# First expert pass over the second token half: tokens become stationary, weights load in four-chunk slabs, GELUs run per group, and the spill is laid out by token

A Trainium2 kernel in raw Bass, reviewed for correctness before it was run.

## The reference

~~~python
import jax, jax.numpy as jnp
from jax import lax
import numpy as np
D_MODEL = 1024
BATCH = 1
SEQ = 512
DEPTH = 1
D_MIX = D_MODEL
CONV_CH = D_MIX // 2
CONV_GROUPS = 8
CONV_K = 3
ATT_HEADS = 8
ATT_W = D_MIX - CONV_CH
HEAD_DIM = ATT_W // ATT_HEADS
Q_BLOCK = 128
PROJ_COLS = 3 * CONV_CH + 3 * ATT_W + ATT_HEADS
PEER_HEADS = 8
N_KEYS = 128
N_EXPERTS = N_KEYS * N_KEYS
PEER_TOPK = 16
D_KEY = 256
TOKEN_CHUNK = 128
EPS = 1e-6
kernel_name = "hymba_conv_fox_peer_adaln_block"
def rms_norm(x, g):
    xf = x.astype(jnp.float32)
    y = xf * lax.rsqrt(jnp.mean(xf * xf, axis=-1, keepdims=True) + EPS)
    return (y * g.astype(jnp.float32)).astype(x.dtype)
def modulate(h, shift, scale):
    return h * (1 + scale[:, None, :]) + shift[:, None, :]
def short_gated_conv(conv_b, conv_c, conv_h, conv_w):
    z = conv_c * conv_h
    kern = conv_w.reshape(CONV_K, 1, CONV_CH)
    zc = lax.conv_general_dilated(z, kern, window_strides=(1,), padding=[(CONV_K - 1, 0)],
                                  dimension_numbers=('NWC', 'WIO', 'NWC'),
                                  feature_group_count=CONV_CH)
    return conv_b * zc
def forgetting_attention(q, k, v, log_f):
    _, S_, _, hd = q.shape
    Ft = jnp.cumsum(log_f, axis=1).transpose(0, 2, 1)
    scale = hd ** -0.5
    outs = []
    for i in range(S_ // Q_BLOCK):
        st = i * Q_BLOCK
        en = st + Q_BLOCK
        logits = jnp.einsum('bqhd,bkhd->bhqk', q[:, st:en], k[:, :en]) * scale
        bias = Ft[:, :, st:en, None] - Ft[:, :, None, :en]
        mask = jnp.arange(en)[None, :] <= jnp.arange(st, en)[:, None]
        logits = jnp.where(mask, logits + bias, -jnp.inf)
        p = jax.nn.softmax(logits, axis=-1)
        outs.append(jnp.einsum('bhqk,bkhd->bqhd', p, v[:, :en]))
    return jnp.concatenate(outs, axis=1)
def peer_ffn(h, w_q, sk1, sk2, eu, ev):
    B_, S_, D = h.shape
    q = (h @ w_q).astype(jnp.float32).reshape(B_, S_, PEER_HEADS, 2, D_KEY // 2)
    s1 = jnp.einsum('bshd,nd->bshn', q[..., 0, :], sk1.astype(jnp.float32))
    s2 = jnp.einsum('bshd,nd->bshn', q[..., 1, :], sk2.astype(jnp.float32))
    v1, i1 = lax.top_k(s1, PEER_TOPK)
    v2, i2 = lax.top_k(s2, PEER_TOPK)
    cand_s = (v1[..., :, None] + v2[..., None, :]).reshape(B_, S_, PEER_HEADS, PEER_TOPK * PEER_TOPK)
    cand_i = (i1[..., :, None] * N_KEYS + i2[..., None, :]).reshape(B_, S_, PEER_HEADS, PEER_TOPK * PEER_TOPK)
    top_s, pos = lax.top_k(cand_s, PEER_TOPK)
    eidx = jnp.take_along_axis(cand_i, pos, axis=-1)
    g = jax.nn.softmax(top_s, axis=-1)
    n_chunks = (B_ * S_) // TOKEN_CHUNK
    hc = h.reshape(n_chunks, TOKEN_CHUNK, D)
    ic = eidx.reshape(n_chunks, TOKEN_CHUNK, PEER_HEADS * PEER_TOPK)
    gc = g.reshape(n_chunks, TOKEN_CHUNK, PEER_HEADS * PEER_TOPK)
    def chunk(args):
        ht, it, gt = args
        u = eu[it]
        a = jax.nn.gelu(jnp.einsum('ckd,cd->ck', u, ht).astype(jnp.float32), approximate=False) * gt
        return jnp.einsum('ck,ckd->cd', a.astype(ht.dtype), ev[it])
    out = lax.map(chunk, (hc, ic, gc))
    return out.reshape(B_, S_, D)
def setup_inputs(seed: int = 0) -> dict:
    key = jax.random.key(seed)
    ks = jax.random.split(key, 17)
    nrm = jax.random.normal
    f32 = jnp.float32
    return {
        "x": nrm(ks[0], (BATCH, SEQ, D_MODEL), f32),
        "c": nrm(ks[1], (BATCH, D_MODEL), f32),
        "w_ada": nrm(ks[2], (DEPTH, D_MODEL, 6 * D_MODEL), f32) * (0.5 * D_MODEL ** -0.5),
        "b_ada": 0.01 * nrm(ks[3], (DEPTH, 6 * D_MODEL), f32),
        "norm1_g": 1.0 + 0.02 * nrm(ks[4], (DEPTH, D_MODEL), f32),
        "w_in": nrm(ks[5], (DEPTH, D_MODEL, PROJ_COLS), f32) * D_MODEL ** -0.5,
        "b_fgate": jax.random.uniform(ks[6], (DEPTH, ATT_HEADS), f32, 1.0, 4.0),
        "conv_w": nrm(ks[7], (DEPTH, CONV_K, CONV_CH), f32) * CONV_K ** -0.5,
        "q_norm_g": 1.0 + 0.02 * nrm(ks[8], (DEPTH, HEAD_DIM), f32),
        "k_norm_g": 1.0 + 0.02 * nrm(ks[9], (DEPTH, HEAD_DIM), f32),
        "w_out": nrm(ks[10], (DEPTH, D_MIX, D_MODEL), f32) * D_MIX ** -0.5,
        "norm2_g": 1.0 + 0.02 * nrm(ks[11], (DEPTH, D_MODEL), f32),
        "w_peer_q": nrm(ks[12], (DEPTH, D_MODEL, PEER_HEADS * D_KEY), f32) * D_MODEL ** -0.5,
        "sub_keys_1": nrm(ks[13], (DEPTH, N_KEYS, D_KEY // 2), f32) * (D_KEY // 2) ** -0.5,
        "sub_keys_2": nrm(ks[14], (DEPTH, N_KEYS, D_KEY // 2), f32) * (D_KEY // 2) ** -0.5,
        "expert_u": nrm(ks[15], (DEPTH, N_EXPERTS, D_MODEL), f32) * D_MODEL ** -0.5,
        "expert_v": nrm(ks[16], (DEPTH, N_EXPERTS, D_MODEL), f32) * 0.5,
    }
def reference(x, c, w_ada, b_ada, norm1_g, w_in, b_fgate, conv_w, q_norm_g, k_norm_g,
              w_out, norm2_g, w_peer_q, sub_keys_1, sub_keys_2, expert_u, expert_v):
    B_, S_, _ = x.shape
    cuts = [CONV_CH, 2 * CONV_CH, 3 * CONV_CH, 3 * CONV_CH + ATT_W,
            3 * CONV_CH + 2 * ATT_W, 3 * CONV_CH + 3 * ATT_W]
    for l in range(DEPTH):
        mod = jax.nn.silu(c) @ w_ada[l] + b_ada[l]
        sh1, sc1, g1, sh2, sc2, g2 = jnp.split(mod, 6, axis=-1)
        h = modulate(rms_norm(x, norm1_g[l]), sh1, sc1)
        p = h @ w_in[l]
        cb, cc, ch, q, k, v, fg = jnp.split(p, cuts, axis=-1)
        y_conv = short_gated_conv(cb, cc, ch, conv_w[l])
        q = rms_norm(q.reshape(B_, S_, ATT_HEADS, HEAD_DIM), q_norm_g[l]).astype(jnp.float32)
        k = rms_norm(k.reshape(B_, S_, ATT_HEADS, HEAD_DIM), k_norm_g[l]).astype(jnp.float32)
        v = v.reshape(B_, S_, ATT_HEADS, HEAD_DIM).astype(jnp.float32)
        log_f = jax.nn.log_sigmoid((fg + b_fgate[l]).astype(jnp.float32))
        y_att = forgetting_attention(q, k, v, log_f).reshape(B_, S_, ATT_W).astype(x.dtype)
        y = jnp.concatenate([y_conv, y_att], axis=-1) @ w_out[l]
        x = x + g1[:, None, :] * y
        h2 = modulate(rms_norm(x, norm2_g[l]), sh2, sc2)
        y2 = peer_ffn(h2, w_peer_q[l], sub_keys_1[l], sub_keys_2[l], expert_u[l], expert_v[l])
        x = x + g2[:, None, :] * y2
    return x
_drawn_inputs = setup_inputs
def setup_inputs(seed=0):
    import zlib
    import numpy as np
    out = dict(_drawn_inputs(seed))
    spreads = {}
    factors = {'b_ada': 3.659,
     'norm1_g': 4.715,
     'q_norm_g': 64.0,
     'k_norm_g': 64.0,
     'norm2_g': 39.632,
     'b_fgate': 16.799}
    for name, (base, spread) in spreads.items():
        noise = np.random.default_rng([zlib.crc32(name.encode()), seed]).standard_normal(out[name].shape)
        drawn = base * np.exp(spread * noise) if base else spread * noise
        out[name] = __import__('jax').numpy.asarray(drawn.astype(out[name].dtype))
    for name, factor in factors.items():
        out[name] = (out[name] * factor).astype(out[name].dtype)
    return out
~~~

## The kernel before

This version passed the check below.

Parts that the change does not touch are left out, as marked.

~~~python
from contextlib import ExitStack
import concourse.bass as bass
from concourse import mybir
F32 = mybir.dt.float32
F32R = mybir.dt.float32r
BF16 = mybir.dt.bfloat16
U32 = mybir.dt.uint32
ALU = mybir.AluOpType
ACT = mybir.ActivationFunctionType
AX = mybir.AxisListType
P = 128
D = 1024
T = 512
DK = D // P
TT = T // P
HEADS = 8
HD = 64
CT = 4
TOPK = 16
NK = 128
PH = 8
EPS = 1e-6
LOWEST = -3.0e38
MASKED = -1.0e30
RING = 4
LINE = 1024
AREA = 107 * 1024 + 256
C_V, C_Q, C_CONV, C_OUT, C_PEER, C_U, C_E = 0, 4, 12, 24, 32, 48, 176
ADA = 48
LATE_PARTS = (2, 4, 5, 3)
HEAD_TILES = (2, 2, 4, 2, 2, 4, 2, 2)
OUT_TILES = (2, 2, 2, 2, 2, 1, 1, 0)
ADA_RING = 2
ADA_SUMMED = (7, 8)
TOK_GROUP = 8
TOK_BLOCK = 32
GROUP = 4
HALF = T // 2
PAIR = TT // 2
ROWS = 8
SPLIT = D // 2
COEFS = 4
COEF_RING = 8
BEHIND = 5
POOL_LO = 2
PAIRED = 2
U_A2, U_T, U_B, U_C = 31, 33, 36, 100
BODY_CHUNKS = 16
BODY_GROUPS = 8
GROUPS = HALF // TOK_GROUP
BLOCKS = HALF // TOK_BLOCK
TAKE_GROUPS = 8
SCORE_RING = 3
DECAY_RING = 4
SM_C, SM_BADA, SM_G1, SM_G2, SM_CW, SM_GQ, SM_GK, SM_BF = 0, 8, 56, 64, 72, 84, 85, 86
SM_N = SM_BF + 1
def build(nc, x_t, small, w_fg, sub_keys, w_ada, w_front, out_t):
    gelu_dram = nc.dram_tensor("gelu_spill", (NK, P, HALF), F32).ap()
    decay_dram = nc.dram_tensor("decay_rows", (HEADS, T), F32).ap()
    gate_dram = nc.dram_tensor("gate_spill", (NK // GROUP, P, BLOCKS, GROUP * TOK_BLOCK), F32).ap()
    with ExitStack() as ctx:
        def sb(name, shape, dt):
            return ctx.enter_context(nc.sbuf_tensor(name, shape, dt))
        def sem(name):
            return ctx.enter_context(nc.semaphore(name))
        mod = sb("mod", [P, ADA], F32)
        stat = sb("stat", [P, 2, 4, TT], F32)
# ... lines 68 to 147 left out
        pos_ab = at("pos_ab", 100, [P, 2, PH * TOPK], U32)
        pos_of = at("pos_of", 101, [P, 2, PH * TOPK], BF16)
        esum = at("esum", 101.5, [P, 2, TT * PH], F32)
        gout = at("gout", 0, [P, RING, HALF], F32)
        same_key = at("same_key", 18, [P, 2, TOK_GROUP, NK], BF16)
        onehot = at("onehot", 38, [P, 2, TOK_GROUP, 3 * NK], F32R)
        gblock = at("gblock", 62, [P, 2, NK * TOK_BLOCK], F32)
        values_in = at("values_in", 62, [P, RING, D], F32)
        gates = at("gates", 78, [P, 2, BLOCKS, GROUP * TOK_BLOCK], F32)
        prod = at("prod", 4, [P, RING, HALF], F32)
        value = at("value", 22, [P, PAIRED, D - SPLIT], F32)
        value_hi = at("value_hi", 26, [P, PAIRED, SPLIT], F32R)
        value_lo = at("value_lo", 14, [P, PAIRED, SPLIT], F32R)
        phi = at("phi", 18, [P, PAIRED, HALF], F32R)
        plo = at("plo", 20, [P, PAIRED, HALF], F32R)
        rows = [at(f"rows{m}", 30 + 4 * m, [P, D], F32) for m in range(ROWS)]
        acc = at("acc", 86, [P, PAIR, D], F32)
        coef = at("coef", 94, [P, PAIR, P], F32)
        gate_of = at("gate_of", 95, [P, PAIR, P], F32)
        expert = at("expert", 102, [P, 3, HALF], F32)
        row_at = at("row_at", 105, [P, HALF], U32)
        coef_at = at("coef_at", 106, [P, HALF], U32)
        token = sb("token", [P, PAIR], F32)
        zero = sb("zero", [P, 1], F32)
        ps = ctx.enter_context(nc.psum_tensor("ps", [P, 8, 512], F32))
        second_v = ps[:, 4, 0:PH * TOPK].rearrange("p (h b) -> p h b", b=TOPK)
        index_of = ps[:, 4, PH * TOPK:3 * PH * TOPK].rearrange("p (k a h) -> p k a h", k=2, h=PH)
        tok = ps[:, 5, 0:4 * TAKE_GROUPS * TOK_GROUP].rearrange("p (m n) -> p m n", m=4)
        BANK = D // 2
        sums = [ps[:, 4:6, :].rearrange("p b n -> p (b n)"), ps[:, 7, :]]
        u_again = ps[:, 6, 0:HALF]
        raw_loaded = [sem(f"raw_loaded{s}") for s in range(RING)]
        hi_ready = sem("hi_ready")
        lo_ready = sem("lo_ready")
# ... lines 182 to 242 left out
        scores_taken = sem("scores_taken")
        scores_ranked = sem("scores_ranked")
        topk_done = sem("topk_done")
        gate_exp = sem("gate_exp")
        gates_ready = sem("gates_ready")
        slots_done = sem("slots_done")
        slots_taken = sem("slots_taken")
        gate_hi_ready = sem("gate_hi_ready")
        gelu_done = sem("gelu_done")
        gelu_stored = [sem(f"gelu_stored{s}") for s in range(RING)]
        onehot_ready = sem("onehot_ready")
        scat_done = sem("scat_done")
        scat_hi_taken = sem("scat_hi_taken")
        scat_added = sem("scat_added")
        gate_stored = [sem(f"gate_stored{b}") for b in range(2)]
        gate_in = [sem(f"gate_in{b}") for b in range(2)]
        values_loaded = [sem(f"values_loaded{s}") for s in range(RING)]
        values_ready = sem("values_ready")
        value_hi_ready = sem("value_hi_ready")
# ... lines 262 to 276 left out
        QK_BANKS = (0, 1, 2, 7)
# ... lines 278 to 304 left out
            both = ps[:, 2 * half:2 * half + 2, :].rearrange("p b (t n) -> p (b t) n", n=2 * NK)
            return both[:, :, part * NK:(part + 1) * NK].rearrange("p t n -> p n t")
        block = ctx.enter_context(nc.Block())
        @block.sync
        def _(sp):
            def load(c, slot, lo_before):
                if lo_before is not None:
                    sp.wait_ge(lo_ready, lo_before)
                sp.dma_start(raw[:, slot, :], w_front[c]).then_inc(raw_loaded[slot], 16)
            def load_again(e, s):
                if isinstance(e, int) and e < POOL_LO + RING:
                    sp.wait_ge(lo_ready, C_E + e - RING + 1)
                else:
                    sp.wait_ge(u_lo_ready, e - (POOL_LO + RING - 1))
                sp.dma_start(raw[:, s % RING, :], w_front[C_U + e]).then_inc(raw_loaded[s % RING], 16)
            def values_load(e, s):
                if not isinstance(e, int) or e >= RING:
                    sp.wait_ge(values_ready, e - (RING - 1))
                    sp.wait_ge(value_lo_ready, e - (RING - 1))
                sp.dma_start(values_in[:, s % RING, :], w_front[C_E + e]).then_inc(values_loaded[s % RING], 16)
            def load_front(c):
                load(c, c % RING, c - RING + 1 if c >= RING else None)
# ... lines 327 to 368 left out
                    ada_load(a)
                for n in step_chunks(h):
                    load_front(C_CONV + n + RING)
                for a in tiles[ADA_RING:]:
                    ada_load(a)
            for j in range(DK):
                for a in out_tiles(j):
                    ada_load(a)
                load_front(C_OUT + RING + j)
            for c in range(C_OUT + RING + DK, C_U + 7):
                load_front(c)
            def u_step(e, q, s, again=None):
                if again is None:
                    load(C_U + 7 + e, (s + 3) % RING, C_U + 4 + e)
                elif again < 6:
                    load_again(again, again)
                sp.wait_ge(gelu_done, e + 3)
                sp.dma_start(gelu_dram[e], gout[:, s, :]).then_inc(gelu_stored[s], 16)
            def gate_store(b, buf):
                sp.wait_ge(scat_added, 8 * b + 10)
                sp.dma_start(gate_dram.rearrange("g p b n -> b p g n")[b],
                             gblock[:, buf, :].rearrange("p (g n) -> p g n", n=GROUP * TOK_BLOCK))\
                  .then_inc(gate_stored[buf], 16)
            with sp.Fori(0, U_B // RING) as i:
                for s in range(RING):
                    u_step(i * RING + s, i, s)
            with sp.Fori(0, (U_C - U_B) // BODY_CHUNKS) as i:
# ... lines 396 to 402 left out
            for e in range(U_C, NK):
                u_step(e, e // RING, e % RING, again=e - (NK - 7) if e >= NK - 7 else None)
                if e == U_C + 10:
# ... lines 406 to 409 left out
                    for f in range(RING):
                        values_load(f, f)
            def v_step(e, s, chunk=True, values=True, group=None):
                if chunk:
                    load_again(e + 6, s + 6)
# ... lines 415 to 433 left out
        def _(pool):
# ... lines 435 to 441 left out
            g.iota(iota_key[:, :], [[1, NK]], base=0, channel_multiplier=0,
                   allow_small_or_imprecise_dtypes=True).then_inc(consts, 1)
            g.iota(iota_slot[:, :], [[1, TOPK]], base=0, channel_multiplier=0,
                   allow_small_or_imprecise_dtypes=True).then_inc(consts, 1)
            pool.wait_ge(consts, 8)
            g.affine_select(out=ident[:, :], in_=ident[:, :], compare_op=ALU.not_equal, fill=1.0, base=0,
                            pattern=[[-1, P]], channel_multiplier=1).then_inc(consts, 1)
# ... lines 449 to 452 left out
            for b in range(P // HD):
                part = slice(b * HD, (b + 1) * HD)
                pool.wait_ge(consts, 11 + b)
                g.memset(head_ones[part, part], 1.0).then_inc(consts, 1)
            def lo_part(c, s):
                pool.wait_ge(hi_ready, c + 1)
                g.tensor_tensor(wlo[:, s, :], raw[:, s, :], whi[:, s, :].bitcast(F32), ALU.subtract)\
                 .then_inc(lo_ready, 1)
            pool.wait_ge(consts, 13)
            g.iota(token[:, :], [[P, PAIR]], base=0, channel_multiplier=1,
                   allow_small_or_imprecise_dtypes=True).then_inc(token_ready, 1)
            pool.wait_ge(token_ready, 1)
            for c in range(RING):
                lo_part(c, c)
                if c < DK // 4:
                    for k in (2 * c, 2 * c + 1):
                        pool.wait_ge(ahi_ready, k + 1)
                        g.tensor_tensor(alo[:, k, :], hfull[:, k % 2, :], ahi[:, k, :].bitcast(F32), ALU.subtract)\
                         .then_inc(alo_first_ready, 1)
            for c in range(RING, 2 * RING):
                lo_part(c, c % RING)
            pool.wait_ge(ada1_done, 2)
            pool.wait_ge(ahi_ready, DK // 2)
            pool.wait_ge(lo_ready, 2 * RING)
            for h in range(HEADS):
                other = slice((1 - h % 2) * HD, (2 - h % 2) * HD)
                if h >= 1:
                    pool.wait_ge(zeros_ready, h)
                g.memset(q_of[h][other, :], 0.0).then_inc(zeros_ready, 1)
            pool.wait_ge(zeros_ready, HEADS)
            with pool.Fori(2, C_E // RING) as i:
                for s in range(RING):
                    lo_part(i * RING + s, s)
            def fetch_row(m):
                n, t, slot = m // PAIR, m % PAIR, m % ROWS
                if m >= ROWS:
                    pool.wait_ge(row_added, m - ROWS + 1)
                g.indirect_dma_start(rows[slot][:, :], None, w_front.rearrange("c p n -> (c p) n"),
                                     bass.IndirectOffsetOnAxis(row_at[:, t * P + n:t * P + n + 1], 0))\
                 .then_inc(row_in[slot], 16)
            def fetch_coef(m):
                n, t = m // PAIR, m % PAIR
                g.indirect_dma_start(coef[:, t, n:n + 1], None,
                                     gelu_dram.rearrange("e p (t o) -> (e p t) o", o=1),
                                     bass.IndirectOffsetOnAxis(coef_at[:, t * P + n:t * P + n + 1], 0))\
                 .then_inc(coef_in[n // COEFS % COEF_RING], 16)
            for e in range(POOL_LO):
                lo_part(C_E + e, e)
            pool.wait_ge(places_ready, 1)
            for m in range(ROWS):
                fetch_row(m)
            for s in range(RING):
                pool.wait_ge(gelu_stored[s], 16 * (NK // RING + 1))
            ahead = 4 * COEFS
            for m in range(ahead):
                fetch_coef(m)
            for m in range(ROWS, PAIR * NK):
                fetch_row(m)
                k = m - ROWS + ahead
                if k < PAIR * NK:
                    fetch_coef(k)
        @block.scalar
        def _(act):
            a = nc.scalar
            def split(c, slot, loads, used):
                act.wait_ge(raw_loaded[slot], 16 * loads)
                if used is not None:
                    act.wait_ge(chunk_used, used)
                a.activation(whi[:, slot, :], raw[:, slot, :], ACT.Copy).then_inc(hi_ready, 1)
            def split_front(c):
                split(c, c % RING, c // RING + 1, c - RING + 1 if c >= RING else None)
            act.sem_inc(gelu_done, 2)
            act.sem_inc(scat_added, 2)
            for s in range(RING):
                act.sem_inc(gelu_stored[s], 16)
            for b in range(2):
                act.sem_inc(gate_stored[b], 16)
            act.wait_ge(small_in, 16)
            a.activation(silu[:, 0, :], sm[:, SM_C:SM_C + DK], ACT.Exp, scale=-1.0).then_inc(exp_c, 1)
            def square(out, k):
                a.activation(out, xt[:, k, :], ACT.Square).then_inc(sq_ready, 1)
            def norm_root(n, out, bank):
                act.wait_ge(ss_ready, n + 1)
                a.activation(out, ps[:, bank, :], ACT.Sqrt, bias=eps[:, :], scale=1.0 / D).then_inc(std_ready, 1)
            def modulated_hi(n, k, part):
                act.wait_ge(hraw_ready, n * DK + k + 1)
                if n == 0 and k < DK // 2:
# ... lines 540 to 543 left out
                    act.wait_ge(hfull_ready, k + 1)
                    a.activation(ahi[:, k, :], hfull[:, k % 2, :], ACT.Copy).then_inc(ahi_ready, 1)
                    return
                a.activation(ahi[:, k, :], (hraw, hraw2)[n][:, k % 2, :], ACT.Identity, bias=sh(part, k)).then_inc(ahi_ready, 1)
            act.wait_ge(eps_ready, 1)
            a.activation(root_scratch[:, :], eps[:, :], ACT.Sqrt)
# ... lines 550 to 565 left out
            for c in range(C_V + 1, C_Q):
                split_front(c + 3)
            act.wait_ge(chunk_used, C_Q)
            for t in range(TT):
                a.activation(vt[:, t, :], ps[:, t, :], ACT.Copy).then_inc(v_taken, 1)
# ... lines 571 to 580 left out
            for i in range(2 * CT):
                split_front(C_Q + i + 3)
                act.wait_ge(chunk_used, C_Q + i + 1)
                if i >= 2:
                    act.wait_ge(qsq_lo_ready, i - 1)
# ... lines 586 to 592 left out
            def conv_part(n):
                act.wait_ge(chunk_used, C_CONV + n + 1)
                i = n // 3
                if n % 3 == 0:
# ... lines 597 to 646 left out
            for c in range(2 * PH):
                split_front(C_PEER + c + 3)
                act.wait_ge(chunk_used, C_PEER + c + 1)
                if c >= 2:
                    act.wait_ge(scores_done, c - 1)
                a.activation(pq[:, c % 2, :], ps[:, c % 2, :], ACT.Copy).then_inc(pq_taken, 1)
                if c >= 1:
                    scores_take(c - 1)
            scores_take(2 * PH - 1)
            def u_step(e, q, s):
                split(None, (s + 3) % RING, q + (C_U // RING + 1 + (s >= 1)), e + C_U)
                act.wait_ge(chunk_used, e + (C_U + 1))
                act.wait_ge(gelu_stored[s], 16 * (q + 1))
                a.activation(gout[:, s, :], ps[:, 6 + s % 2, 0:HALF], ACT.Gelu).then_inc(gelu_done, 1)
            with act.Fori(0, U_A2 // RING) as i:
                for s in range(RING):
                    u_step(i * RING + s, i, s)
            def weights_exp(pair):
                act.wait_ge(topk_done, pair + 1)
                some = slice(pair * HALF, (pair + 1) * HALF)
                a.activation(picked[:, 2, some], picked[:, 2, some], ACT.Exp).then_inc(gate_exp, 1)
            for e in range(U_A2 // RING * RING, U_B):
                u_step(e, e // RING, e % RING)
# ... lines 670 to 688 left out
            def again_split(e, q, s):
                act.wait_ge(raw_loaded[s], 16 * (q + (C_E // RING + 1)))
                if isinstance(e, int) and e < PAIRED:
                    act.wait_ge(chunk_used, C_E + e - RING + 1)
                else:
                    act.wait_ge(chunk_used, e + (C_E - PAIRED + 1))
                a.activation(whi[:, s % PAIRED, :], raw[:, s, :], ACT.Copy).then_inc(hi_ready, 1)
            def value_take(e, q, s):
                act.wait_ge(values_loaded[s], 16 * (q + 1))
                if not isinstance(e, int) or e >= PAIRED:
                    act.wait_ge(values_used, e - (PAIRED - 1))
                a.activation(value_hi[:, s % PAIRED, :], values_in[:, s, 0:SPLIT], ACT.Copy).then_inc(value_hi_ready, 1)
                a.activation(value[:, s % PAIRED, :], values_in[:, s, SPLIT:D], ACT.Copy).then_inc(values_ready, 1)
            def prod_hi(e, s):
                act.wait_ge(prod_ready, e + 1)
                a.activation(phi[:, s % PAIRED, :], prod[:, s % PAIRED, :], ACT.Copy).then_inc(phi_ready, 1)
            def u_last(e):
                act.wait_ge(chunk_used, e + (C_U + 1))
                act.wait_ge(gelu_stored[e % RING], 16 * (e // RING + 1))
                a.activation(gout[:, e % RING, :], ps[:, 6 + e % 2, 0:HALF], ACT.Gelu).then_inc(gelu_done, 1)
            def v_step(e, q, s, chunk=True, take=True):
                act.wait_ge(chunk_used, e + (C_E + 1))
                if not isinstance(e, int) or e >= RING:
                    act.wait_ge(prod_ready, e - (RING - 1))
                else:
                    act.wait_ge(gelu_stored[s], 16 * (NK // RING + 1))
                a.activation(gout[:, s, :], u_again, ACT.Gelu).then_inc(gelu_done, 1)
                if chunk:
                    again_split(e + PAIRED, q + (s + PAIRED) // RING, (s + PAIRED) % RING)
                prod_hi(e, s)
                if take:
                    value_take(e + 1, q + (s + 1) // RING, (s + 1) % RING)
            u_step(NK - RING, NK // RING - 1, 0)
            for e in range(NK - RING + 1, NK):
                if e < NK - 1:
                    again_split(e - (NK - RING + 1), 0, e - (NK - RING + 1))
                u_last(e)
            value_take(0, 0, 0)
            for e in range(RING):
                v_step(e, 0, e)
                if e == 1:
                    weights_exp(1)
            with act.Fori(1, NK // RING - 1) as i:
                for s in range(RING):
                    v_step(i * RING + s, i, s)
            for e in range(NK - RING, NK):
                v_step(e, e // RING, e % RING, chunk=e + PAIRED < NK, take=e + 1 < NK)
        @block.vector
        def _(dve):
# ... lines 738 to 745 left out
            dve.drain()
            v.tensor_tensor(silu[:, 0, :], sm[:, SM_C:SM_C + DK], silu[:, 2, :], ALU.mult).then_inc(silu_ready, 1)
            def add_square(k):
                dve.wait_ge(sq_ready, DK + k + 1)
                if k == 0:
                    v.tensor_copy(sqsum[:, :], sq2[:, 0, :]).then_inc(sq_added, 1)
                else:
                    dve.drain()
                    v.tensor_tensor(sqsum[:, :], sqsum[:, :], sq2[:, k % 2, :], ALU.add).then_inc(sq_added, 1)
            def norm_reciprocal(n):
                dve.wait_ge(std_ready, n + 1)
                v.reciprocal((rstd, rstd2)[n][:, :], (std[:, 0, :], std2[:, :])[n])
            def make_hraw(n, k):
# ... lines 759 to 762 left out
                v.scalar_tensor_tensor((hraw, hraw2)[n][:, k % 2, :], xt[:, k, :], gs[:, n, k:k + 1],
                                       (rstd, rstd2)[n][:, :],
                                       ALU.mult, ALU.mult).then_inc(hraw_ready, 1)
            def make_alo(n, k, part):
                dve.wait_ge(ahi_ready, n * DK + k + 1)
                v.scalar_tensor_tensor(alo[:, k, :], (hraw, hraw2)[n][:, k % 2, :], sh(part, k),
                                       ahi[:, k, :].bitcast(F32),
                                       ALU.add, ALU.subtract).then_inc(alo_ready, 1)
            def modulated(n, part, first, beyond):
                for k in range(first, beyond + 1):
# ... lines 773 to 783 left out
            def take_mod(n, done, bank=7):
                first = LATE_PARTS[n] * DK
                dve.wait_ge(adasum_done, done)
                v.tensor_tensor(mod[:, first:first + DK], ps[:, bank, first:first + DK],
                                sm[:, SM_BADA + first:SM_BADA + first + DK], ALU.add).then_inc(mod_ready, 1)
            def first_ada(half, k):
                dve.wait_ge(ada1_in[half * DK + k], 16)
# ... lines 791 to 793 left out
            def first_mod(half):
# ... lines 795 to 797 left out
                v.tensor_tensor(columns(mod[:, 0:2 * DK]), columns(ps[:, 7, 0:2 * DK]),
                                columns(sm[:, SM_BADA:SM_BADA + 2 * DK]), ALU.add).then_inc(mod_ready, 1)
                dve.drain()
                k0 = half * DK // 2
# ... lines 802 to 836 left out
            def head_normed(i):
# ... lines 838 to 841 left out
                if i >= CT:
                    v.scalar_tensor_tensor(kn[:, i % CT, :], ps[:, QK_BANKS[i % 4], :], sm[:, SM_GK:SM_GK + 1], rstd[:, :],
                                           ALU.mult, ALU.mult).then_inc(qk_ready, 1)
                    return
                for b in range(2):
# ... lines 847 to 959 left out
            v.tensor_copy(slot_of[:, :, :], iota_slot[:, :].unsqueeze(2).to_broadcast([P, TOPK, PH * TOPK]))
            def pick_experts(t, last=False):
                values = top_v[:, t, :, :].rearrange("p (h s) a -> p h s a", s=2)
                v.tensor_copy(second_v, values[:, :, 1, :])
# ... lines 964 to 1035 left out
            def make_onehots(g, s):
# ... lines 1037 to 1045 left out
                v.tensor_tensor(o[:, :, NK:2 * NK], same, hi, ALU.mult)
                v.tensor_tensor(o[:, :, 2 * NK:3 * NK], same, lo, ALU.mult).then_inc(onehot_ready, 1)
            def add_lo(g, s):
                for half in range(2):
                    dve.wait_ge(scat_hi_taken, g * 2 + (half + 1))
                    v.tensor_tensor(group_gates(s, half), group_gates(s, half), group_sums(1, half), ALU.add)\
                     .then_inc(scat_added, 1)
            def scatter_steps(i, final=False):
                for s in range(TAKE_GROUPS):
                    if s + 1 < TAKE_GROUPS:
# ... lines 1056 to 1065 left out
            scatter_steps(takes - 1, final=True)
            dve.wait_ge(scat_done, 4 + 2 * GROUPS)
            pick_experts(2)
            pick_experts(3, last=True)
            fetched = [picked[:, k, HALF:T] for k in range(3)]
            dve.wait_ge(token_ready, 1)
            v.scalar_tensor_tensor(expert[:, 0, :], fetched[0], float(NK), fetched[1], ALU.mult, ALU.add)
            dve.drain()
            v.tensor_scalar(expert[:, 1, :], expert[:, 0, :], float(C_E * P), None, ALU.add)
            for t in range(PAIR):
                some = slice(t * P, (t + 1) * P)
                v.tensor_scalar(expert[:, 2, some], expert[:, 0, some], float(HALF), token[:, t:t + 1], ALU.mult, ALU.add)
            dve.drain()
            v.tensor_copy(row_at[:, :], expert[:, 1, :])
            v.tensor_copy(coef_at[:, :], expert[:, 2, :]).then_inc(places_ready, 1)
            def make_prod(e):
                g, s = e // GROUP, e % GROUP
                dve.wait_ge(gelu_done, NK + 3 + e)
                if s == 0:
                    dve.wait_ge(gate_in[g % 2], 16 * (g // 2 + 1))
                if e >= PAIRED:
                    dve.wait_ge(values_used, e - PAIRED + 1)
                v.tensor_tensor(prod[:, e % PAIRED, :].rearrange("p (b t) -> p b t", t=TOK_BLOCK),
                                gout[:, e % RING, :].rearrange("p (b t) -> p b t", t=TOK_BLOCK),
                                gates[:, g % 2, :, s * TOK_BLOCK:(s + 1) * TOK_BLOCK], ALU.mult).then_inc(prod_ready, 1)
            def again_lo(e):
                dve.wait_ge(hi_ready, C_E + e + 1)
                v.tensor_tensor(wlo[:, e % PAIRED, :], raw[:, e % RING, :], whi[:, e % PAIRED, :].bitcast(F32),
                                ALU.subtract).then_inc(u_lo_ready, 1)
            def scale_coefs(b):
                dve.wait_ge(coef_in[b % COEF_RING], 16 * PAIR * COEFS * (b // COEF_RING + 1))
                some = slice(b * COEFS, (b + 1) * COEFS)
                v.tensor_tensor(coef[:, :, some], coef[:, :, some], gate_of[:, :, some], ALU.mult)
# ... lines 1099 to 1141 left out
            for n, j in enumerate((4, 5, 6, 7, 0, 1, 2, 3)):
                dve.wait_ge(out_done, n // 2 + 1)
                for f in range(2):
                    total = ps[:, 4 * f + j // 2, j % 2 * HALF:(j % 2 + 1) * HALF]
                    x_j = xt[:, j, f * HALF:(f + 1) * HALF]
                    v.scalar_tensor_tensor(x_j, total, sh(5, j), x_j, ALU.mult, ALU.add).then_inc(out_ready, 1)
        @block.tensor
        def _(pe):
            mm = nc.tensor.matmul
            pe.sem_inc(scat_done, 4)
            def column(k):
                return slice(k * P, (k + 1) * P)
            def product(out, pairs):
                for n, ((shi, slo), (mhi, mlo)) in enumerate(pairs):
                    mm(out, shi, mhi, start=n == 0, stop=False)
                    mm(out, shi, mlo, start=False, stop=False)
                    last = mm(out, slo, mhi, start=False, stop=n == len(pairs) - 1)
                return last
            def weights(slot, k):
                return whi[:, slot, column(k)], wlo[:, slot, column(k)]
            def project(c, out, hi, lo):
                pe.wait_ge(lo_ready, c + 1)
                product(out, [(weights(c % RING, k), (hi[:, k, :], lo[:, k, :])) for k in range(DK)])\
                    .then_inc(chunk_used, 1)
            def project_as_ready(chunks, outs, hi, lo, waits):
                for n, (k, hi_wait, lo_wait) in enumerate(waits):
                    def lo_product(c, out):
                        last = mm(out, weights(c % RING, k)[0], lo[:, k, :], start=False, stop=n == DK - 1)
                        if n == DK - 1:
                            last.then_inc(chunk_used, 1)
                    pe.wait_ge(*(lo_wait if n else hi_wait))
                    for c, out in zip(chunks, outs):
                        if n == 0:
                            pe.wait_ge(lo_ready, c + 1)
                        wh, wl = weights(c % RING, k)
                        mm(out, wh, hi[:, k, :], start=n == 0, stop=False)
# ... lines 1178 to 1215 left out
            for c in range(C_V, C_Q):
                pe.wait_ge(lo_ready, c + 1)
                for half in range(2):
# ... lines 1219 to 1227 left out
                    for t in range(TT):
                        last = mm(ps[:, t, :], alo[:, k, column(t)], wh, start=False, stop=k == DK - 1)
                last.then_inc(chunk_used, 1)
            pe.wait_ge(wfg_lo_ready, 1)
            product(ps[:, 5, :], [((wfg_hi[:, column(k)], wfg_lo[:, column(k)]), (ahi[:, k, :], alo[:, k, :]))
                                  for k in range(DK)]).then_inc(fg_done, 1)
            def head_squares(i):
                pe.wait_ge(qsq_lo_ready, i + 1)
                out = ps[:, 3 + i % 2, :]
                mm(out, head_ones_r[:, :], qsq_hi[:, i % 2, :], start=True, stop=False)
                mm(out, head_ones_r[:, :], qsq_lo[:, i % 2, :], start=False, stop=True).then_inc(qss_ready, 1)
            for i in range(2 * CT):
                if i < 3:
# ... lines 1241 to 1315 left out
            pe.wait_ge(sq_ready, 2 * DK)
            mm(ps[:, 2, :], ones[:, :], sq2[:, (DK - 1) % 2, :], start=False, stop=True).then_inc(ss_ready, 1)
            late_modulation(2, bank=6)
            def key_scores(c):
# ... lines 1320 to 1327 left out
            project_as_ready([C_PEER, C_PEER + 1], [ps[:, 0, :], ps[:, 1, :]], ahi, alo,
                             [(k, (ahi_ready, DK + k + 1), lo_parts(1, k)) for k in range(DK)])
            key_scores(0)
            for c in range(2, 2 * PH):
                pe.wait_ge(pq_taken, c - 1)
                project(C_PEER + c, ps[:, c % 2, :], ahi, alo)
                key_scores(c - 1)
            key_scores(2 * PH - 1)
            pe.wait_ge(mod_ready, 6)
            def u_tile(e, s, tokens=slice(HALF, T), out=None, again=False):
                pe.wait_ge(gelu_done, e + (2 if again and (not isinstance(e, int) or e > NK) else 1))
                if again and (not isinstance(e, int) or e >= NK + POOL_LO):
                    pe.wait_ge(u_lo_ready, e - (NK + POOL_LO - 1))
                else:
                    pe.wait_ge(lo_ready, e + (C_U + 1))
                product(ps[:, 6 + s % 2, 0:HALF] if out is None else out,
                        [(weights(s % RING, k), (ahi[:, k, tokens], alo[:, k, tokens])) for k in range(DK)])\
                    .then_inc(chunk_used, 1)
            def scatter(g, s):
                pe.wait_ge(onehot_ready, g + 1)
                for k in range(TOK_GROUP):
                    o = onehot[:, s % 2, k, :]
                    if k % 4 == 0:
                        pe.wait_ge(scat_added, g * 2 + (k // 4 + 1))
                    last = mm(ps[:, k // 2, k % 2 * 2 * NK:(k % 2 + 1) * 2 * NK], o[:, 0:NK], o[:, NK:3 * NK],
                              start=True, stop=True)
                    if k % 4 == 3:
                        last.then_inc(scat_done, 1)
            with pe.Fori(0, U_A2 // RING) as i:
                for s in range(RING):
                    u_tile(i * RING + s, s)
            for e in range(U_A2 // RING * RING, U_B):
                u_tile(e, e)
                if e == U_T:
                    pe.wait_ge(gates_ready, 1)
                    for k in range(3):
                        for t in range(PAIR):
                            last = nc.tensor.transpose(ps[:, k, column(t)], picked[:, k, column(t)], ident[:, :])
                    last.then_inc(slots_done, 1)
            pe.wait_ge(slots_taken, 3)
            with pe.Fori(0, (U_C - U_B) // BODY_CHUNKS) as i:
                for m in range(BODY_CHUNKS):
                    u_tile(i * BODY_CHUNKS + (U_B + m), m)
                    for j in groups_after(m):
                        scatter(i * BODY_GROUPS + j, j)
            with pe.Fori(U_C // RING, NK // RING) as i:
                for s in range(RING):
                    u_tile(i * RING + s, s)
            def v_tile(e, s, final=False):
                pe.wait_ge(prod_ready, e + 1)
                pe.wait_ge(values_ready, e + 1)
                slot = s % PAIRED
                for j in (4, 5, 6, 7, 0, 1, 2, 3):
                    out = ps[:, j // 2, j % 2 * HALF:(j % 2 + 1) * HALF]
                    if j >= DK // 2:
                        last = mm(out, value[:, slot, column(j - DK // 2)], prod[:, slot, :],
                                  start=False, stop=final, skip_group_check=True)
# ... lines 1385 to 1392 left out
                    if final and j % 2 == 1:
                        if j == 5:
                            pe.wait_ge(row_added, PAIR * NK)
                            pe.wait_ge(gelu_done, 2 + 2 * NK)
                        for i in (j - 1, j):
                            for t in range(PAIR):
                                at_i = slice(i % 2 * HALF + t * P, i % 2 * HALF + (t + 1) * P)
                                turned = nc.tensor.transpose(ps[:, 4 + j // 2, at_i], acc[:, t, column(i)], ident[:, :])
                        turned.then_inc(out_done, 1)
                if not final:
                    last.then_inc(values_used, 1)
            def again(e, s):
                u_tile(e + NK, s % PAIRED, tokens=slice(0, HALF), out=u_again, again=True)
            pe.wait_ge(zero_ready, 1)
            pe.wait_ge(scat_added, 2 + 2 * GROUPS)
            for b in range(DK // 2):
                mm(ps[:, b, 0:1], ident[:, :], zero[:, :], start=True, stop=True)
            for e in range(PAIRED):
                again(e, e)
            with pe.Fori(0, NK // PAIRED - 1) as i:
                for s in range(PAIRED):
                    v_tile(i * PAIRED + s, s)
# ... lines 1415 to 1417 left out
def kernel(x, c, w_ada, b_ada, norm1_g, w_in, b_fgate, conv_w, q_norm_g, k_norm_g,
# ... lines 1419 to 1436 left out
    small = np.concatenate([
        features(c[0]), features(b_ada[0]), features(norm1_g[0]), features(norm2_g[0]),
        conv_w[0].reshape(3, CT, P).transpose(2, 1, 0).reshape(P, 3 * CT),
        np.tile(q_norm_g[0], P // HD)[:, None], np.tile(k_norm_g[0], P // HD)[:, None],
# ... lines 1441 to 1451 left out
    aps = [nc.dram_tensor(n, a.shape, F32, kind="ExternalInput").ap() for n, a in arrays.items()]
    out_t = nc.dram_tensor("out_t", (D, T), F32, kind="ExternalOutput").ap()
# ... lines 1454 to 1457 left out
~~~

## The change

The first pass over the expert-U weights used to make one 256-column tile per chunk of 128 experts. It now holds 128 tokens as the stationary operand and streams four chunks of experts as a 512-column moving operand, so each accumulation fills a whole PSUM bank. A slab carries two of the eight contraction blocks for four chunks; four slabs finish a group, with one bank per token tile. ScalarE then needs two wide GELUs and SP two wide stores per group instead of four of each. The spill becomes token-major, and the gather addresses follow as `token * 16384 + expert`.

~~~diff
--- before.py
+++ after.py
@@ -54,9 +54,9 @@
 DECAY_RING = 4
 SM_C, SM_BADA, SM_G1, SM_G2, SM_CW, SM_GQ, SM_GK, SM_BF = 0, 8, 56, 64, 72, 84, 85, 86
 SM_N = SM_BF + 1
 def build(nc, x_t, small, w_fg, sub_keys, w_ada, w_front, out_t):
-    gelu_dram = nc.dram_tensor("gelu_spill", (NK, P, HALF), F32).ap()
+    gelu_dram = nc.dram_tensor("gelu_spill", (PAIR, P, NK // RING, RING * P), F32).ap()
     decay_dram = nc.dram_tensor("decay_rows", (HEADS, T), F32).ap()
     gate_dram = nc.dram_tensor("gate_spill", (NK // GROUP, P, BLOCKS, GROUP * TOK_BLOCK), F32).ap()
     with ExitStack() as ctx:
         def sb(name, shape, dt):
@@ -153,8 +153,9 @@
         onehot = at("onehot", 38, [P, 2, TOK_GROUP, 3 * NK], F32R)
         gblock = at("gblock", 62, [P, 2, NK * TOK_BLOCK], F32)
         values_in = at("values_in", 62, [P, RING, D], F32)
         gates = at("gates", 78, [P, 2, BLOCKS, GROUP * TOK_BLOCK], F32)
+        gelus = [gout[:, 2 * t:2 * t + 2, :].rearrange("p s n -> p (s n)") for t in range(PAIR)]
         prod = at("prod", 4, [P, RING, HALF], F32)
         value = at("value", 22, [P, PAIRED, D - SPLIT], F32)
         value_hi = at("value_hi", 26, [P, PAIRED, SPLIT], F32R)
         value_lo = at("value_lo", 14, [P, PAIRED, SPLIT], F32R)
@@ -168,8 +169,9 @@
         row_at = at("row_at", 105, [P, HALF], U32)
         coef_at = at("coef_at", 106, [P, HALF], U32)
         token = sb("token", [P, PAIR], F32)
         zero = sb("zero", [P, 1], F32)
+        spill_at = sb("spill_at", [P, PAIR], F32)
         ps = ctx.enter_context(nc.psum_tensor("ps", [P, 8, 512], F32))
         second_v = ps[:, 4, 0:PH * TOPK].rearrange("p (h b) -> p h b", b=TOPK)
         index_of = ps[:, 4, PH * TOPK:3 * PH * TOPK].rearrange("p (k a h) -> p k a h", k=2, h=PH)
         tok = ps[:, 5, 0:4 * TAKE_GROUPS * TOK_GROUP].rearrange("p (m n) -> p m n", m=4)
@@ -248,9 +250,10 @@
         slots_done = sem("slots_done")
         slots_taken = sem("slots_taken")
         gate_hi_ready = sem("gate_hi_ready")
         gelu_done = sem("gelu_done")
-        gelu_stored = [sem(f"gelu_stored{s}") for s in range(RING)]
+        u_first_done = sem("u_first_done")
+        gelu_stored = [sem(f"gelu_stored{t}") for t in range(PAIR)]
         onehot_ready = sem("onehot_ready")
         scat_done = sem("scat_done")
         scat_hi_taken = sem("scat_hi_taken")
         scat_added = sem("scat_added")
@@ -310,8 +313,13 @@
             def load(c, slot, lo_before):
                 if lo_before is not None:
                     sp.wait_ge(lo_ready, lo_before)
                 sp.dma_start(raw[:, slot, :], w_front[c]).then_inc(raw_loaded[slot], 16)
+            def load_slab(g, j, slot, lo_before):
+                sp.wait_ge(lo_ready, lo_before)
+                some = w_front[bass.ds(g * RING + C_U, RING), :, 2 * j * P:2 * (j + 1) * P]
+                sp.dma_start(raw[:, slot, :].rearrange("p (c n) -> p c n", c=RING), some.rearrange("c p n -> p c n"))\
+                  .then_inc(raw_loaded[slot], 16)
             def load_again(e, s):
                 if isinstance(e, int) and e < POOL_LO + RING:
                     sp.wait_ge(lo_ready, C_E + e - RING + 1)
                 else:
@@ -374,17 +382,21 @@
             for j in range(DK):
                 for a in out_tiles(j):
                     ada_load(a)
                 load_front(C_OUT + RING + j)
-            for c in range(C_OUT + RING + DK, C_U + 7):
+            for c in range(C_OUT + RING + DK, C_U):
                 load_front(c)
+            for e in range(7):
+                load_slab(e // RING, e % RING, e % RING, C_U + e - RING + 1)
             def u_step(e, q, s, again=None):
                 if again is None:
-                    load(C_U + 7 + e, (s + 3) % RING, C_U + 4 + e)
+                    load_slab(q + (s + 7) // RING, (s + 3) % RING, (s + 3) % RING, e + (C_U + 4))
                 elif again < 6:
                     load_again(again, again)
-                sp.wait_ge(gelu_done, e + 3)
-                sp.dma_start(gelu_dram[e], gout[:, s, :]).then_inc(gelu_stored[s], 16)
+                if s == RING - 1:
+                    for t in range(PAIR):
+                        sp.wait_ge(gelu_done, e + 2 + t)
+                        sp.dma_start(gelu_dram[t, :, q, :], gelus[t]).then_inc(gelu_stored[t], 16)
             def gate_store(b, buf):
                 sp.wait_ge(scat_added, 8 * b + 10)
                 sp.dma_start(gate_dram.rearrange("g p b n -> b p g n")[b],
                              gblock[:, buf, :].rearrange("p (g n) -> p g n", n=GROUP * TOK_BLOCK))\
@@ -492,18 +504,18 @@
                  .then_inc(row_in[slot], 16)
             def fetch_coef(m):
                 n, t = m // PAIR, m % PAIR
                 g.indirect_dma_start(coef[:, t, n:n + 1], None,
-                                     gelu_dram.rearrange("e p (t o) -> (e p t) o", o=1),
+                                     gelu_dram.rearrange("t p g (e o) -> (t p g e) o", o=1),
                                      bass.IndirectOffsetOnAxis(coef_at[:, t * P + n:t * P + n + 1], 0))\
                  .then_inc(coef_in[n // COEFS % COEF_RING], 16)
             for e in range(POOL_LO):
                 lo_part(C_E + e, e)
             pool.wait_ge(places_ready, 1)
             for m in range(ROWS):
                 fetch_row(m)
-            for s in range(RING):
-                pool.wait_ge(gelu_stored[s], 16 * (NK // RING + 1))
+            for t in range(PAIR):
+                pool.wait_ge(gelu_stored[t], 16 * (NK // RING + 1))
             ahead = 4 * COEFS
             for m in range(ahead):
                 fetch_coef(m)
             for m in range(ROWS, PAIR * NK):
@@ -522,10 +534,10 @@
             def split_front(c):
                 split(c, c % RING, c // RING + 1, c - RING + 1 if c >= RING else None)
             act.sem_inc(gelu_done, 2)
             act.sem_inc(scat_added, 2)
-            for s in range(RING):
-                act.sem_inc(gelu_stored[s], 16)
+            for t in range(PAIR):
+                act.sem_inc(gelu_stored[t], 16)
             for b in range(2):
                 act.sem_inc(gate_stored[b], 16)
             act.wait_ge(small_in, 16)
             a.activation(silu[:, 0, :], sm[:, SM_C:SM_C + DK], ACT.Exp, scale=-1.0).then_inc(exp_c, 1)
@@ -654,11 +666,17 @@
                     scores_take(c - 1)
             scores_take(2 * PH - 1)
             def u_step(e, q, s):
                 split(None, (s + 3) % RING, q + (C_U // RING + 1 + (s >= 1)), e + C_U)
+                if s == RING - 1:
+                    group_gelu(e, q)
+            def group_gelu(e, q):
+                act.wait_ge(u_first_done, q + 1)
+                act.wait_ge(gelu_stored[0], 16 * (q + 1))
+                a.activation(gelus[0], ps[:, 6, :], ACT.Gelu).then_inc(gelu_done, RING - 1)
                 act.wait_ge(chunk_used, e + (C_U + 1))
-                act.wait_ge(gelu_stored[s], 16 * (q + 1))
-                a.activation(gout[:, s, :], ps[:, 6 + s % 2, 0:HALF], ACT.Gelu).then_inc(gelu_done, 1)
+                act.wait_ge(gelu_stored[1], 16 * (q + 1))
+                a.activation(gelus[1], ps[:, 7, :], ACT.Gelu).then_inc(gelu_done, 1)
             with act.Fori(0, U_A2 // RING) as i:
                 for s in range(RING):
                     u_step(i * RING + s, i, s)
             def weights_exp(pair):
@@ -701,18 +719,14 @@
                 a.activation(value[:, s % PAIRED, :], values_in[:, s, SPLIT:D], ACT.Copy).then_inc(values_ready, 1)
             def prod_hi(e, s):
                 act.wait_ge(prod_ready, e + 1)
                 a.activation(phi[:, s % PAIRED, :], prod[:, s % PAIRED, :], ACT.Copy).then_inc(phi_ready, 1)
-            def u_last(e):
-                act.wait_ge(chunk_used, e + (C_U + 1))
-                act.wait_ge(gelu_stored[e % RING], 16 * (e // RING + 1))
-                a.activation(gout[:, e % RING, :], ps[:, 6 + e % 2, 0:HALF], ACT.Gelu).then_inc(gelu_done, 1)
             def v_step(e, q, s, chunk=True, take=True):
                 act.wait_ge(chunk_used, e + (C_E + 1))
                 if not isinstance(e, int) or e >= RING:
                     act.wait_ge(prod_ready, e - (RING - 1))
                 else:
-                    act.wait_ge(gelu_stored[s], 16 * (NK // RING + 1))
+                    act.wait_ge(gelu_stored[s // 2], 16 * (NK // RING + 1))
                 a.activation(gout[:, s, :], u_again, ACT.Gelu).then_inc(gelu_done, 1)
                 if chunk:
                     again_split(e + PAIRED, q + (s + PAIRED) // RING, (s + PAIRED) % RING)
                 prod_hi(e, s)
@@ -721,9 +735,9 @@
             u_step(NK - RING, NK // RING - 1, 0)
             for e in range(NK - RING + 1, NK):
                 if e < NK - 1:
                     again_split(e - (NK - RING + 1), 0, e - (NK - RING + 1))
-                u_last(e)
+            group_gelu(NK - 1, NK // RING - 1)
             value_take(0, 0, 0)
             for e in range(RING):
                 v_step(e, 0, e)
                 if e == 1:
@@ -1071,11 +1085,13 @@
             dve.wait_ge(token_ready, 1)
             v.scalar_tensor_tensor(expert[:, 0, :], fetched[0], float(NK), fetched[1], ALU.mult, ALU.add)
             dve.drain()
             v.tensor_scalar(expert[:, 1, :], expert[:, 0, :], float(C_E * P), None, ALU.add)
+            v.tensor_scalar(spill_at[:, :], token[:, :], float(NK * P), None, ALU.mult)
+            dve.drain()
             for t in range(PAIR):
                 some = slice(t * P, (t + 1) * P)
-                v.tensor_scalar(expert[:, 2, some], expert[:, 0, some], float(HALF), token[:, t:t + 1], ALU.mult, ALU.add)
+                v.tensor_scalar(expert[:, 2, some], expert[:, 0, some], 1.0, spill_at[:, t:t + 1], ALU.mult, ALU.add)
             dve.drain()
             v.tensor_copy(row_at[:, :], expert[:, 1, :])
             v.tensor_copy(coef_at[:, :], expert[:, 2, :]).then_inc(places_ready, 1)
             def make_prod(e):
@@ -1333,17 +1349,24 @@
                 project(C_PEER + c, ps[:, c % 2, :], ahi, alo)
                 key_scores(c - 1)
             key_scores(2 * PH - 1)
             pe.wait_ge(mod_ready, 6)
-            def u_tile(e, s, tokens=slice(HALF, T), out=None, again=False):
-                pe.wait_ge(gelu_done, e + (2 if again and (not isinstance(e, int) or e > NK) else 1))
-                if again and (not isinstance(e, int) or e >= NK + POOL_LO):
-                    pe.wait_ge(u_lo_ready, e - (NK + POOL_LO - 1))
-                else:
-                    pe.wait_ge(lo_ready, e + (C_U + 1))
-                product(ps[:, 6 + s % 2, 0:HALF] if out is None else out,
-                        [(weights(s % RING, k), (ahi[:, k, tokens], alo[:, k, tokens])) for k in range(DK)])\
-                    .then_inc(chunk_used, 1)
+            def u_slab(e, s):
+                pe.wait_ge(lo_ready, e + (C_U + 1))
+                wh, wl = (w[:, s % RING, :].rearrange("p (c k n) -> p c k n", c=RING, k=2) for w in (whi, wlo))
+                for t in range(PAIR):
+                    out = ps[:, 6 + t, :].rearrange("p (c n) -> p c n", c=RING)
+                    if s % RING == 0:
+                        pe.wait_ge(gelu_done, e + 1 + t)
+                    for n in range(2):
+                        k = s % RING * 2 + n
+                        tokens = column(PAIR + t)
+                        mm(out, ahi[:, k, tokens], wh[:, :, n, :], start=k == 0, stop=False)
+                        mm(out, ahi[:, k, tokens], wl[:, :, n, :], start=False, stop=False)
+                        last = mm(out, alo[:, k, tokens], wh[:, :, n, :], start=False, stop=k == DK - 1)
+                    if t == 0 and s % RING == RING - 1:
+                        last.then_inc(u_first_done, 1)
+                last.then_inc(chunk_used, 1)
             def scatter(g, s):
                 pe.wait_ge(onehot_ready, g + 1)
                 for k in range(TOK_GROUP):
                     o = onehot[:, s % 2, k, :]
@@ -1354,11 +1377,11 @@
                     if k % 4 == 3:
                         last.then_inc(scat_done, 1)
             with pe.Fori(0, U_A2 // RING) as i:
                 for s in range(RING):
-                    u_tile(i * RING + s, s)
+                    u_slab(i * RING + s, s)
             for e in range(U_A2 // RING * RING, U_B):
-                u_tile(e, e)
+                u_slab(e, e)
                 if e == U_T:
                     pe.wait_ge(gates_ready, 1)
                     for k in range(3):
                         for t in range(PAIR):
@@ -1366,14 +1389,14 @@
                     last.then_inc(slots_done, 1)
             pe.wait_ge(slots_taken, 3)
             with pe.Fori(0, (U_C - U_B) // BODY_CHUNKS) as i:
                 for m in range(BODY_CHUNKS):
-                    u_tile(i * BODY_CHUNKS + (U_B + m), m)
+                    u_slab(i * BODY_CHUNKS + (U_B + m), m)
                     for j in groups_after(m):
                         scatter(i * BODY_GROUPS + j, j)
             with pe.Fori(U_C // RING, NK // RING) as i:
                 for s in range(RING):
-                    u_tile(i * RING + s, s)
+                    u_slab(i * RING + s, s)
             def v_tile(e, s, final=False):
                 pe.wait_ge(prod_ready, e + 1)
                 pe.wait_ge(values_ready, e + 1)
                 slot = s % PAIRED
@@ -1401,9 +1424,18 @@
                         turned.then_inc(out_done, 1)
                 if not final:
                     last.then_inc(values_used, 1)
             def again(e, s):
-                u_tile(e + NK, s % PAIRED, tokens=slice(0, HALF), out=u_again, again=True)
+                if not isinstance(e, int) or e > 0:
+                    pe.wait_ge(gelu_done, e + (NK + 2))
+                else:
+                    pe.wait_ge(gelu_done, NK + 1)
+                if not isinstance(e, int) or e >= POOL_LO:
+                    pe.wait_ge(u_lo_ready, e - (POOL_LO - 1))
+                else:
+                    pe.wait_ge(lo_ready, e + (C_E + 1))
+                product(u_again, [(weights(s % PAIRED, k), (ahi[:, k, 0:HALF], alo[:, k, 0:HALF])) for k in range(DK)])\
+                    .then_inc(chunk_used, 1)
             pe.wait_ge(zero_ready, 1)
             pe.wait_ge(scat_added, 2 + 2 * GROUPS)
             for b in range(DK // 2):
                 mm(ps[:, b, 0:1], ident[:, :], zero[:, :], start=True, stop=True)
~~~

## The check

The check is the build for the chip, then a run in the instruction-level simulator with its race detector on. The run must end, and the outputs must be finite and agree with the reference within bounds. The ways it can end:

A. it passes
B. a data race: two accesses to the same memory (SBUF, PSUM or DRAM) that nothing orders, a PSUM bank conflict among them
C. a semaphore race: a wait that different increments can meet, or an increment or clear that is not ordered with a wait and can change what the wait sees
D. deadlock or hang: instructions wait on each other for ever, whether the build finds the cycle, the simulator stops, or the run times out
E. NaN or inf turns up in an output or on the way
F. wrong values: finite, but they differ from the reference by more than the check allows
G. a read of memory that was never written or still holds another tile's data, or an access out of bounds
H. the build refuses the kernel: no space, an operand or instruction that the hardware rules do not allow, or a check of the builder such as low-precision accumulation
I. the chip stops the program with an error

## The review, before the run

**gelu_done, the most rewired semaphore.** It starts at 2. Group q adds `RING - 1` after bank 6 and 1 after bank 7, giving 4q+5 and then 4q+6.
- SP waits `e + 2 + t` with e = 4q+3, which is 4q+5 and 4q+6: exact.
- PE waits `e + 1 + t` with e = 4q, which is 4q+1 and 4q+2: the previous group's two GELUs. The first group is covered by the initial 2.
- The pass ends at 130, as before. `again(0)` waits 129, the last bank-6 GELU; `again(1)` waits 131. `make_prod` keeps its counts.
- ScalarE alone increments it, in order.

**PSUM banks 6 and 7.** PE writes bank 6+t. ScalarE reads bank 6 after `u_first_done` (q+1, attached to the last t=0 matmul of the fourth slab) and bank 7 after `chunk_used` e+49. Both tiles open with one start at k=0 and close at k=7. Groups stay open across slabs, but the scatters and slot transposes between slabs use banks 0–3, so no start flag clears them. `mod_ready` 6 still precedes the first write. The row sums in bank 7 need gathered coefficients, hence both final stores.

**gout and the stores.** `gelus[t]` covers slots 2t and 2t+1. A GELU waits `gelu_stored[t]` at 16(q+1), so the previous store has drained. The final count is 16·33, which Pool and `v_step` (through `s // 2`) wait for. One store is in flight per semaphore.

**Slab loads.** Slab e+7 is group `q + (s + 7) // RING`, part and slot (s+3)%4, with lo wait e+52; all equal the old chunk arithmetic. One load, split, lo part and `chunk_used` increment remain per slab, so `raw_loaded`, `hi_ready` and `lo_ready` totals hold at 176. Raw and whi reuse is guarded as before.

**Layout.** A slab is [p, c, 2·128]. `wh[:, :, n, :]` gives [p, 4, 128] for k = 2(s%4)+n, matching the stationary `ahi[:, k, tokens]` with tokens at column 2+t. The moving width is 512, one bank. The output column is c·128+n, so the spill's flat index is token·16384 + g·512 + c·128 + n, and g·512 + c·128 + n is the expert id i1·128+i2. The maximum is 4,194,303, exact in fp32. `spill_at` is written and drained before use.

**Deadlock at the tail.** ScalarE runs `u_step(124)`, two `again_split`s, then `group_gelu(127)`. The splits need `chunk_used` 173 and 174, so only slabs 124 and 125. Slab 124 needs group 30's GELUs, issued in `u_step(123)`. SP's `load_again(4)` and `(5)` need lo 177 and 178, which follow those splits and precede SP's wait for 129. The last group's GELU needs group 30's stores, issued at e=123. No cycle.

**Deadlock mid-pass.** PE at slab 4q now needs the GELUs from ScalarE step 4q−1, tighter than the old two-tile slack. At U_T = 33 it needs only step 31. In the body, a ScalarE take placed at its scatter's slab stays safe.

**Numerics.** The same three products run with operand roles swapped and accumulate in fp32. The V projection already uses tokens as stationary.

**Least trust.** SP's `u_step` formerly ignored `q`; now it selects both the slab and the spill column. The body call is not shown, but both visible calls pass e // RING. Smaller doubts are the increment of 3 on an activation (the Trainium skill's overview page says compute semaphores go up by 1, though `sem_inc` already uses 2 and 4), `bass.ds` with a loop value, and 8 more bytes of SBUF.

A 83%, B 3%, C 2%, D 4%, E 0.5%, F 3%, G 1%, H 3%, I 0.5%.

Forecast: A

## The result

The version passed the check. It also gave the right result on a Trainium2 chip.

## Why

The run passed and the chip gave the right result. No earlier try or run with a part left out is shown, so the slips named below are reasoned from the code and are not run.

**Banks 6 and 7 between PE and ScalarE.** `gelu_done` starts at 2. Group q adds `RING - 1` after the bank 6 GELU, reaching 4q+5, and 1 after the bank 7 GELU, reaching 4q+6. PE opens the next use of each bank behind `pe.wait_ge(gelu_done, e + 1 + t)`. With e = 4q that is 4q+1 and 4q+2, exactly the previous group's two GELUs. Without the `+ t`, PE could open bank 7 at 4q+1, while ScalarE may still be reading it.

In the other direction, `last.then_inc(u_first_done, 1)` fires only on the fourth slab's last t = 0 matmul. Bank 6 can then be read while PE still fills bank 7. Without the test `s % RING == RING - 1`, the count would reach 1 after slab 0 and the first GELU could read a partial sum. Bank 7 is released by `chunk_used` at e+49.

**Sums that stay open over four slabs.** `start=k == 0` and `stop=k == DK - 1` use the k of the whole contraction, `s % RING * 2 + n`. Each bank therefore has one start per group. The scatters and slot transposes issued between slabs write banks 0 to 3, so their start flags do not reach banks 6 and 7. A start tied to `n == 0` would have discarded the earlier slabs' sums.

**`gout` and the stores.** SP stores behind `sp.wait_ge(gelu_done, e + 2 + t)`. With e = 4q+3 that is 4q+5 and 4q+6. Waiting 4q+5 for both would let the second store read `gelus[1]` before its GELU finished.

In this pass a group's GELU overwrites its half only after `gelu_stored[t]` reaches 16(q+1). That is the initial 16 plus q completed stores, so each semaphore has at most one store in flight. The total of 528 therefore means that all 32 stores have landed. Pool waits for it on both semaphores before `fetch_coef`, and `v_step` waits through `gelu_stored[s // 2]` before reusing the slots.

**Layout and addresses.** Bank column c·128+n of group g is expert 512g + 128c + n. The store goes to `gelu_dram[t, :, q, :]`, whose flat index is token·16384 + expert. The address is `expert` plus `spill_at`, with `spill_at` equal to token times `float(NK * P)`. Its maximum, 4,194,303, is below 2^24 and exact in fp32. Keeping the old address, `expert` times `float(HALF)` plus `token`, would have gathered other coefficients, finite and wrong.

The added `dve.drain()` matters too. `spill_at` is a per-partition scalar of the very next instruction. The Trainium skill's page "VectorE: DVE Perf Modes" reports such an operand read stale when nothing separates the two.

**No cycle.** In code order, SP's `u_step` loads slab e+7 and only then waits for the GELUs. That load needs the low part of slab e+3, whose split precedes the group GELU in ScalarE's `u_step`. At the tail, both `again_split` calls precede `group_gelu(NK - 1, ...)`. They need `chunk_used` 173 and 174, that is, slabs 124 and 125. `load_again(4)` and `load_again(5)` therefore get lo 177 and 178 before SP waits for 129.

**Not settled by the printed lines.** SP's body call of `u_step` is left out, as are ScalarE's body and the row sums on VectorE. That SP's body passes a correct `q` is inferred from the pass, since a wrong one would load or store the wrong group. No timing is shown.

## On a chip

The check's race detector counts a PSUM bank conflict as a race, but a simulator pass is not a measurement of two engines meeting in one bank and quadrant on the chip, which the Trainium skill's page "PSUM — Partial Sum Buffer" says raises an error and can corrupt data; here the waits on `gelu_done`, `u_first_done` and `chunk_used` order PE's and ScalarE's accesses to banks 6 and 7 in this pass. It also leaves open how the chip's own GELU tables round, and whether the increment of 3 on an activation behaves. The stated right result on a Trainium2 chip answers these for that run; nothing shown covers repeated runs or other inputs.

## The review in hindsight

The forecast was right. The deciding step was counting `gelu_done` by value: "Group q adds `RING - 1` after bank 6 and 1 after bank 7, giving 4q+5 and then 4q+6." Setting those numbers beside SP's `e + 2 + t` and PE's `e + 1 + t` closed both the bank reuse and the store order.

The second deciding step was carrying a bank column through to "token·16384 + g·512 + c·128 + n" and matching it to the gather address, which closed the wrong-values case for the spill and its gather. The tail was walked in code order with real counts, so the deadlock suspicion ended on numbers.

The place given the least trust was fairly chosen: SP's `u_step` began to use `q`, and one of its callers is left out. The result supports that caller without showing it. The doubt over an increment of 3 was also fair, since the page's rule says 1 and the code already used 2 and 4 in `sem_inc`; the pass shows it works here. No real flaw was found.

## What to carry to other kernels

When several small steps are merged into one group and a semaphore keeps its old total, write down its value after each new increment and compare it with every wait on every engine, including those in the next phase. When a sum stays open across loop steps, check that the start flag follows the whole contraction and that nothing between the steps starts in the same bank. When a spill changes layout, derive the flat index from the writer and from the gather separately, and, if the address is computed in fp32, check that the largest one stays below 2^24. When a helper begins to use an argument it used to ignore, check every caller.
